# A change to a kernel

A Trainium2 kernel in Tile. Each change is traced through the code before it is run; then its result is given, and at the end why.

## The inputs

From the reference program:

~~~python
D_MODEL = 1024
BATCH = 1
SEQ = 1024
DEPTH = 1
CHUNK = 64
D_MIX = D_MODEL
LRU_WIDTH = D_MIX // 4
LRU_HEADS = 4
LRU_HEAD_DIM = LRU_WIDTH // LRU_HEADS
CONV_WIDTH = 4
LRU_C = 8.0
FOX_WIDTH = D_MIX // 2
FOX_HEAD_DIM = 64
FOX_HEADS = FOX_WIDTH // FOX_HEAD_DIM
Q_BLOCK = 128
RWKV_WIDTH = D_MIX - LRU_WIDTH - FOX_WIDTH
RWKV_HEAD_DIM = 64
RWKV_HEADS = RWKV_WIDTH // RWKV_HEAD_DIM
DECAY_RANK = 32
AAA_RANK = 32
GATE_RANK = 64
N_GROUPS = 4
EXPERTS_PER_GROUP = 4
N_EXPERTS = N_GROUPS * EXPERTS_PER_GROUP
TOP_K = 2
D_EXPERT = 256
NORM_EPS = 1e-6
GN_EPS = 64e-5
LRU_COLS = 2 * LRU_WIDTH
FOX_COLS = 3 * FOX_WIDTH + FOX_HEADS
RWKV_COLS = 3 * RWKV_WIDTH + DECAY_RANK + AAA_RANK + GATE_RANK
D_IN = LRU_COLS + FOX_COLS + RWKV_COLS
kernel_name = 'hybrid_rglru_fox_rwkv7_hiermoe'
~~~

## The kernel

This version passes the check below. Parts that the changes do not touch are left out, as marked.

~~~python
import math
from contextlib import ExitStack
import numpy as np
import concourse.bass as bass
import concourse.tile as tile
from concourse import mybir
from concourse._compat import with_exitstack
F32 = mybir.dt.float32
F16 = mybir.dt.float16
BF16 = mybir.dt.bfloat16
I32 = mybir.dt.int32
AF = mybir.ActivationFunctionType
ALU = mybir.AluOpType
AX = mybir.AxisListType
PSUM = bass.MemoryType.PSUM
DRAM = bass.MemoryType.DRAM
IOA = bass.IndirectOffsetOnAxis
P = 128
S = 1024
D = 1024
NT = S // P
NK = D // P
CH = 64
NCH = S // CH
NE = 16
CAP = 192
EPS = 1e-6
GN_EPS = 64e-5
# ... lines 29 to 34 stand in the diff
_c = 0
for _n, _w in (("mu", 7), ("w0", 2), ("a0", 2), ("kk", 2), ("ka", 2), ("rk", 2), ("lng", 2), ("lnb", 2),
               ("cw", 8), ("cb", 2), ("ba", 2), ("bx", 2), ("lam", 2), ("lg", 2), ("fg", 4), ("g1", 8)):
    PV[_n] = _c
    _c += _w
NPV = _c
BR = {}
_c = 0
for _n, _w in (("g2", 1024), ("fb", 8), ("qn", 64), ("kn", 64), ("gb", 4), ("eb", 16)):
# ... lines 44 to 48 left out
for _n, _w in (("id", 128), ("m0", 192), ("m1", 192), ("tri", 128), ("ones", 128), ("stri", 128), ("tin", 512),
               ("hb", 128), ("b2", 2), ("si", 64), ("iota", 256), ("mq", 128), ("mk", 128), ("tokid", 8),
# ... lines 51 to 55 left out
def hybrid_layer(ctx: ExitStack, tc: tile.TileContext, d, out, dbg=None, stop=99):
    nc = tc.nc
    V, A, G, PE = nc.vector, nc.scalar, nc.gpsimd, nc.tensor
    cnt = [0]
    def T(pool, shape, dt, tag, bufs=None):
        cnt[0] += 1
        kw = {} if bufs is None else {"bufs": bufs}
        return pool.tile(shape, dt, tag=tag, name=f"{tag}_{cnt[0]}", **kw)
    def pool(name, side=None, bufs=1, **kw):
        return tc.tile_pool(name=name, bufs=bufs, side=side, reuse_waits="tile", **kw)
    def dump(name, ap):
        if dbg is not None and name in dbg:
            nc.sync.dma_start(dbg[name], ap)
# ... lines 69 to 79 left out
    py = ctx.enter_context(pool("py"))
    psA = opnp("psA", "right")
    psH = opnp("psH")
    pd = ctx.enter_context(tc.tile_pool(name="pd", bufs=1, space=DRAM))
    def PA():
        return T(psA, [P, 1024], F32, "pa", bufs=2)
# ... lines 86 to 90 left out
    pw = opn("pw")
    pa4 = opn("pa4")
    hT = [T(ph, [P, 2, NK, 512], F16, f"h{k}") for k in range(2)]
    px = opn("px", "right")
    def wload(src):
        st = T(pw, [P, NK, P], F32, "wst", bufs=3)
        nc.sync.dma_start(st, src)
        return st
# ... lines 99 to 108 left out
    def C(n):
        return cf[:, CF[n][0]:CF[n][1]]
    def vec(n, i=0):
        return pv[:, PV[n] + i:PV[n] + i + 1]
    ident = C("id")
# ... lines 114 to 117 left out
    lrw = T(pc, [P, 256], F32, "lrw")
    nc.sync.dma_start(lrw, d["lrw"])
# ... lines 120 to 124 left out
    V.tensor_copy(id16, ident)
    mqb = T(pc, [P, P], BF16, "mqb")
    V.tensor_copy(mqb, C("mq"))
    mkb = T(pc, [P, P], BF16, "mkb")
    V.tensor_copy(mkb, C("mk"))
    idb = T(pc, [P, P], BF16, "idb")
    V.tensor_copy(idb, ident)
    smask = T(pc, [P, NCH, CH], F16, "smask")
    G.memset(smask, 1.0)
    G.memset(smask[:, :, 0:1], 0.0)
    epsb = T(pc, [P, 4], F32, "epsb")
    G.memset(epsb[:, 0:1], EPS)
    G.memset(epsb[:, 1:2], EPS * WS * WS)
    G.memset(epsb[:, 2:3], GN_EPS)
    G.memset(epsb[:, 3:4], 0.0)
    A.activation(epsb[:, 3:4], epsb[:, 3:4], AF.Sqrt)
# ... lines 141 to 148 left out
    def split(src, hi, lo, scale=1.0, eng_hi=None):
        A.activation(hi, src, AF.Copy, scale=scale)
        V.scalar_tensor_tensor(lo, src, scale, hi, op0=ALU.mult, op1=ALU.subtract)
    def inv_sqrt(dst, src, scale, bias, tmp):
        A.activation(tmp, src, AF.Sqrt, scale=scale, bias=bias)
        V.reciprocal(dst, tmp)
    def softplus(dst, u, n, pl, pin=False):
        au = T(pl, [P, n], F32, "sp_a")
        V.tensor_scalar(au, u, -1.0, None, op0=ALU.mult)
        V.tensor_tensor(au, au, u, op=ALU.max)
        e = T(pl, [P, n], F32, "sp_e")
        ex_ = A.activation(e, au, AF.Exp, scale=-1.0)
# ... lines 161 to 163 left out
        V.tensor_scalar(den, e, 2.0, None, op0=ALU.add)
        V.reciprocal(den, den)
        z = T(pl, [P, n], F32, "sp_z")
        V.tensor_tensor(z, e, den, op=ALU.mult)
        z2 = T(pl, [P, n], F32, "sp_z2")
        V.tensor_tensor(z2, z, z, op=ALU.mult)
# ... lines 170 to 174 left out
        V.tensor_tensor(acc, acc, z, op=ALU.mult)
        V.tensor_scalar(den, u, 0.0, None, op0=ALU.max)
        V.tensor_tensor(dst, den, acc, op=ALU.add)
    ss = T(px, [P, NT], F32, "ss1")
    rs = T(px, [P, NT], F32, "rs1")
    for q in range(4):
        dgs = []
        for t in (2 * q, 2 * q + 1):
            xn = T(px, [P, D], F32, "xn", bufs=2)
            A.activation(xn, xts[t], AF.Square, accum_out=ss[:, t:t + 1])
            tm = T(px, [P, 1], F32, "rt", bufs=2)
            inv_sqrt(rs[:, t:t + 1], ss[:, t:t + 1], 1.0 / D, epsb[:, 0:1], tm)
            dg = T(px, [P, P], F32, "dg", bufs=4)
            V.tensor_scalar(dg, ident, rs[:, t:t + 1], None, op0=ALU.mult)
            dgs.append(dg)
        for k2 in range(4):
# ... lines 191 to 196 left out
            for j in range(2):
                k = 2 * k2 + j
                tl = slice((q % 2) * 256, (q % 2) * 256 + 256)
                A.activation(hT[q // 2][:, 0, k, tl], ps[:, j * 256:(j + 1) * 256], AF.Copy, scale=vec("g1", k))
                V.scalar_tensor_tensor(hT[q // 2][:, 1, k, tl], ps[:, j * 256:(j + 1) * 256], vec("g1", k),
                                       hT[q // 2][:, 0, k, tl], op0=ALU.mult, op1=ALU.subtract)
    cls("px", "psH")
    psR = opnp("psR")
    cws = T(pa4, [P, 8], F32, "cws")
    V.tensor_scalar(cws, pv[:, PV["cw"]:PV["cw"] + 8], 1.0 / WS, None, op0=ALU.mult)
    lu = T(pa4, [P, 2], F32, "lu")
    V.tensor_scalar(lu, pv[:, PV["lam"]:PV["lam"] + 2], -1.0, None, op0=ALU.mult)
    spl = T(pa4, [P, 2], F32, "spl")
    softplus(spl, lu, 2, pa4, True)
    p8 = T(pa4, [P, 2], F32, "p8")
    V.tensor_scalar(p8, spl, 8.0, None, op0=ALU.mult)
    m8 = T(pa4, [P, 2], F32, "m8")
    V.tensor_scalar(m8, spl, -8.0, None, op0=ALU.mult)
    def inproj_T(i):
        st = wsts.pop(i) if i in wsts else wload(d["wt"][i])
        w = T(pw, [P, 2, NK, P], F16, "w16", bufs=2)
        split(st, w[:, 0], w[:, 1], WS)
        ps = PA()
        for k in range(NK):
            for wi, hi in ((0, 0), (0, 1), (1, 0)):
# ... lines 222 to 227 stand in the diff
        V.scalar_tensor_tensor(dst[:, 1:], ps[:, 0:S - 1], mu2[:, i:i + 1], dst[:, 1:], op0=ALU.mult, op1=ALU.add)
    pr = opn("pr", "right")
    def RA():
        return T(psR, [P, 1024], F32, "ra", bufs=1)
    def RB():
        return T(psR, [P, 512], F32, "rb", bufs=2)
    def Q(shape=None, dt=F32, bufs=NQ):
        return T(pr, shape or [P, S], dt, "q4", bufs=bufs)
    kri = T(pr, [P, NCH, 3, CH], F32, "kri")
    G.tensor_copy(kri[0:64, :, 1, :], ident[0:64, 0:64].unsqueeze(1).to_broadcast([64, NCH, CH]))
# ... lines 238 to 262 stand in the diff
        A.activation(sg, ps, AF.Sigmoid, bias=vec("w0", ct))
        cum = Q()
        V.tensor_tensor_scan(cum, smask.rearrange("p c t -> p (c t)"), sg, 0.0, op0=ALU.mult, op1=ALU.add)
        gin = sg
        A.activation(gin, cum, AF.Exp, scale=-EXPW)
        gl = T(pr, [P, NCH], F32, "gl")
# ... lines 269 to 295 stand in the diff
        V.tensor_tensor(kk, kk, at, op=ALU.mult)
        for i in range(2):
            V.tensor_tensor(bk[i][:, :, 0, :], c3(kk)[:, 8 * i:8 * i + 8], c3(ginv)[:, 8 * i:8 * i + 8], op=ALU.mult)
        A.activation(at, at, AF.Identity, scale=vec("ka", ct), bias=oka[:, ct:ct + 1])
        V.tensor_tensor(kt_, kt_, at, op=ALU.mult)
        for i in range(2):
            V.tensor_tensor(bk[i][:, :, 1, :], c3(kt_)[:, 8 * i:8 * i + 8], c3(ginv)[:, 8 * i:8 * i + 8], op=ALU.mult)
# ... lines 303 to 316 stand in the diff
                ps = RB()
                for i in range(2):
                    c = 2 * c2 + i
                    PE.matmul(ps[:, i * 192:(i + 1) * 192], bk[c // 8][64 * h:64 * h + 64, c % 8].rearrange("p a b -> p (a b)"),
                              kri[64 * h:64 * h + 64, c].rearrange("p a b -> p (a b)"), start=True, stop=True)
# ... lines 322 to 327 stand in the diff
        for c4 in range(NCH // 4):
            ps = RB()
            for i in range(4):
# ... lines 331 to 357 stand in the diff
        for b in range(2):
            for i in range(2):
                nc.sync.dma_start(tts[i][32 * b:32 * b + 32, :, 32 * b:32 * b + 32],
                                  t1[32 * b + 16 * i:32 * b + 16 * i + 16].rearrange("n m q i -> (m q) n i"))
        tq_ = Q([64, 32, 32])
# ... lines 363 to 383 stand in the diff
            p1 = RB()
# ... lines 385 to 393 stand in the diff
                          start=True, stop=True)
            V.tensor_copy(uc[0:64].rearrange("p h v -> p (h v)"), p2[0:64, 0:P])
# ... lines 396 to 401 stand in the diff
            V.scalar_tensor_tensor(z1, p3[:, 0:P], gl[:, c:c + 1], C("hb"), op0=ALU.mult, op1=ALU.mult)
# ... lines 403 to 445 stand in the diff
            sh = 3 - j
            V.scalar_tensor_tensor(xc[:, sh:], ps[:, 0:S - sh], cws[:, 2 * j + ct:2 * j + ct + 1], xc[:, sh:],
                                   op0=ALU.mult, op1=ALU.add)
    def lru_gates(ct):
        xc = xcs[ct]
        ps = PA()
        mm2(ps, wab[:, ct], xc, 0, P)
        r = rs_[ct] = L()
        A.activation(r, ps, AF.Sigmoid, bias=vec("ba", ct))
        ps = PA()
# ... lines 456 to 461 stand in the diff
        tau = xc
        A.activation(tau, r, AF.Tanh, scale=p8[:, ct:ct + 1])
        A.activation(r, r, AF.Exp, scale=m8[:, ct:ct + 1])
        a2 = L()
        A.activation(a2, r, AF.Square)
        V.scalar_tensor_tensor(tau, a2, 1.0, tau, op0=ALU.add, op1=ALU.mult)
        A.activation(tau, tau, AF.Sqrt)
        V.tensor_tensor(gi, gi, tau, op=ALU.mult)
# ... lines 470 to 515 stand in the diff
    crd = T(pd, [16, S], F16, "crd")
    gqk = T(pc, [P, 64], F32, "gqk")
    V.tensor_tensor(gqk, B("qn"), B("kn"), op=ALU.mult)
    V.tensor_scalar(gqk, gqk, 0.125, None, op0=ALU.mult)
    bia = T(pc, [P, NT, 8], F32, "bia")
    def attn_proj(which, hh, mid=None):
        w = T(pw, [P, 2, NK, 256], F16, "w16", bufs=2)
        for i in range(2):
            st = wload(d["wq"][3 * hh + which][:, :, i * P:(i + 1) * P])
# ... lines 525 to 531 stand in the diff
                for k in range(NK):
# ... lines 533 to 538 stand in the diff
                v1 = T(pa4, [P, 16, 129], F16, "a4", bufs=NL)
                G.memset(v1[:, :, 64:65], 1.0)
                A.activation(v1[:, :, 0:64], p3, AF.Copy, scale=1.0 / WS)
                V.scalar_tensor_tensor(v1[:, :, 65:129], p3, 1.0 / WS, v1[:, :, 0:64], op0=ALU.mult, op1=ALU.subtract)
                nc.sync.dma_start(vd[rows, 4 * hh:4 * hh + 4].rearrange("(t p) h c -> p t (h c)", p=P),
                                  v1.rearrange("p (t h) c -> p t (h c)", t=4))
                continue
            sq = L()
            A.activation(sq, ps, AF.Square)
            s3 = sq.rearrange("p (n v) -> p n v", v=64)
            qss = T(pa4, [P, 3, 16], F32, "qss", bufs=2)
            V.tensor_reduce(qss[:, 0], s3, axis=AX.X, op=ALU.add)
            inv_sqrt(qss[:, 2], qss[:, 0], 1.0 / 64, epsb[:, 1:2], qss[:, 1])
            V.tensor_tensor(s3, p3, qss[:, 2].unsqueeze(2).to_broadcast([P, 16, 64]), op=ALU.mult)
            dst = T(pa4, [P, 16, 2, 64], F16, "a4", bufs=NL)
            if which == 0:
                hi, lo = dst[:, :, 0], dst[:, :, 1]
            else:
                hi, lo = dst[:, :, 1], dst[:, :, 0]
                G.tensor_tensor(s3, s3, gqk.unsqueeze(1).to_broadcast([P, 16, 64]), op=ALU.mult)
            A.copy(hi, s3)
            V.tensor_tensor(lo, s3, hi, op=ALU.subtract)
            dd_ = qd if which == 0 else kd
            nc.sync.dma_start(dd_[rows, 4 * hh:4 * hh + 4].rearrange("(t p) h c -> p t (h c)", p=P),
                              dst.rearrange("p (t h) a b -> p t (h a b)", t=4))
    fst = {}
    def forget1():
        wfs = T(pa4, [P, NK, 8], F32, "wfs")
        nc.sync.dma_start(wfs, d["wf"])
        wf16 = T(pa4, [P, 2, NK, 8], F16, "wf16")
        split(wfs, wf16[:, 0], wf16[:, 1], WS)
        pf_ = PA()
        for t in range(NT):
            for k in range(NK):
                for hi, wi in ((0, 0), (0, 1), (1, 0)):
                    PE.matmul(pf_[:, t * 8:t * 8 + 8], hT[t // 4][:, hi, k, (t % 4) * P:(t % 4) * P + P], wf16[:, wi, k],
                              start=(k == 0 and hi == 0 and wi == 0), stop=(k == NK - 1 and hi == 1))
        u = T(pa4, [P, 64], F32, "fu")
        V.scalar_tensor_tensor(u.rearrange("p (t h) -> p t h", h=8), pf_[:, 0:64].rearrange("p (t h) -> p t h", h=8),
                               -1.0 / WS, B("fb").unsqueeze(1).to_broadcast([P, NT, 8]), op0=ALU.mult, op1=ALU.subtract)
# ... lines 579 to 584 stand in the diff
        PE.matmul(ps[:, 0:64], C("ones"), spf, start=True, stop=True)
        PE.matmul(ps[:, 512:576], C("tri"), spf, start=True, stop=True)
        ex = T(pa4, [P, 64], F32, "ex")
        G.memset(ex[:, 0:8], 0.0)
        for t in range(1, NT):
            V.tensor_tensor(ex[:, 8 * t:8 * t + 8], ex[:, 8 * t - 8:8 * t], ps[:, 8 * t - 8:8 * t], op=ALU.add)
        ncq = T(pa4, [P, NT, 8], F32, "ncq")
        V.tensor_tensor(ncq.rearrange("p t h -> p (t h)"), ps[:, 512:576], ex, op=ALU.add)
        V.tensor_scalar(bia, ncq, PSH, None, op0=ALU.add)
        cst = T(pa4, [P, NT, 8, 2], F16, "cst")
# ... lines 595 to 600 stand in the diff
        for t in range(NT):
            PE.transpose(pst[0:16, t * P:(t + 1) * P], cst[:, t].rearrange("p h r -> p (h r)"), id16)
# ... lines 603 to 620 stand in the diff
    cls("pa4", "pw", "ph")
    po = opn("po")
    def FB(tag, dt=F32, bufs=1):
        t = T(psF, [P, 512], F32, tag, bufs=bufs)
        return t if dt == F32 else t.bitcast(dt)
    KPL = (0, 2, 4, 6, 8, 10)
    KHV = (3, 7)
# ... lines 628 to 634 stand in the diff
    vst = [T(pf, [P, 4, 8, 129], F16, f"v{i}") for i in range(2)]
    ops_, mxs, obs, pvs = {}, {}, {}, {}
    def vload(i):
        nc.scalar.dma_start(vst[i].rearrange("p t h c -> p t (h c)"),
                            vd[512 * i:512 * i + 512].rearrange("(t p) h c -> p t (h c)", p=P))
    def fox_pre(h):
        q3, k1, k2, ql, kh = (T(pf, [P, S], F16, n, bufs=b) for n, b in (("q3", 3), ("k1", 3), ("k2", 2), ("ql", 2), ("kh", 3)))
        nc.sync.dma_start(q3, qd[:, h, :], transpose=True)
# ... lines 643 to 653 left out
    def fox_max(h, qt):
        q3, k1 = ops_[h][0:2]
        n = (qt + 1) * P
        for i, s0 in enumerate(range(0, n, 512)):
# ... lines 658 to 662 left out
            V.tensor_reduce(mxs[h][:, i, qt:qt + 1], sp, axis=AX.X, op=ALU.max)
    def fox_shift(h):
# ... lines 665 to 667 left out
        G.memset(mst[:, :, 0:2], 64.0)
        V.tensor_scalar(mst[:, :, 2], mx, -1.0 / 64, None, op0=ALU.mult)
        V.scalar_tensor_tensor(mst[:, :, 3], mx, -1.0 / 64, mst[:, :, 2], op0=ALU.mult, op1=ALU.subtract)
        ps = FB("m", F16, bufs=NM)
        for t in range(NT):
            PE.transpose(ps[64:68, t * P:(t + 1) * P], mst[:, t], id16)
        A.copy(ops_[h][0][64:68, :], ps[64:68, :])
    SEGS = [(0, kt) for kt in range(4)] + [(1, kt) for kt in range(NT)]
    def fox_av(h, seg):
        i, kt = SEGS[seg]
        q3, _, k2, ql, kh = ops_[h]
# ... lines 679 to 688 left out
        A.activation(pfx, sp, AF.Exp, bias=bia[:, kt, h:h + 1])
# ... lines 690 to 694 left out
        elif seg in KHP:
            G.tensor_scalar(pth, pfx, 1.0, 1.0, op0=ALU.mult, op1=ALU.mult)
        else:
            A.activation(pth, sp, AF.Exp, bias=bia[:, kt, h:h + 1])
        (G if seg in KPL else V).tensor_tensor(ptl, pfx, pth, op=ALU.subtract)
    def fox_pv(h, seg):
# ... lines 701 to 707 left out
        for qt in range(s0 // P, s1 // P):
            j = qt % 4
            qs = slice(qt * P - s0, (qt + 1) * P - s0)
# ... lines 711 to 715 left out
        if kt == 4 * i + 3:
            o4 = ob[:, 0:260].rearrange("p (j v) -> p j v", v=65)
            rl = T(pf, [P, 4], F32, "rl", bufs=2)
            V.reciprocal(rl, o4[:, :, 64])
            oh_ = oal[i][:, :, h * 64:(h + 1) * 64]
            V.tensor_tensor(oh_, o4[:, :, 0:64], rl.unsqueeze(2).to_broadcast([P, 4, 64]), op=ALU.mult)
            osq = T(pf, [P, 4, 64], F32, "osq", bufs=2)
            G.tensor_tensor(osq, oh_, oh_, op=ALU.mult)
            V.tensor_reduce(oss[:, 4 * i:4 * i + 4, h], osq, axis=AX.X, op=ALU.add)
    def wload_o(i):
        w = T(po, [P, 2, 2, D], F16, f"wo{i}")
        for j in range(2):
            st = T(po, [P, D], F32, "wos", bufs=2)
            nc.sync.dma_start(st, d["wo"][i][:, j])
            split(st, w[:, 0, j], w[:, 1, j], WS)
# ... lines 731 to 734 left out
    xpd = T(pd, [S, D], F32, "xpd")
    def partial():
        for t in range(NT):
            qs = slice(t * P, (t + 1) * P)
            xp = T(po, [P, D], F32, "xp", bufs=2)
            nc.sync.dma_start(xp, d["x"][qs, :])
            for hf in range(2):
                ps = FB("op", bufs=NOP)
                cs = slice(hf * 512, hf * 512 + 512)
                for k in (0, 1, 6, 7):
                    for yi, wi in ((0, 0), (0, 1), (1, 0)):
                        PE.matmul(ps, yT[k][:, yi, qs], wo[k // 2][:, wi, k % 2, cs],
                                  start=(k == 0 and yi == 0 and wi == 0), stop=(k == 7 and yi == 1))
                        yield
                V.scalar_tensor_tensor(xp[:, cs], ps, 1.0 / WS, xp[:, cs], op0=ALU.mult, op1=ALU.add)
            nc.sync.dma_start(xpd[qs, :], xp)
    with tc.manual_schedule(engines={mybir.EngineType.PE}):
        fill = partial()
# ... lines 753 to 760 left out
        for u in range(len(units) + LAG):
            if u < len(units):
# ... lines 763 to 773 left out
                if u >= FST:
                    for _ in range(FIL[i]):
                        next(fill, None)
            if u >= LAG:
                fox_pv(*units[u - LAG])
        for _ in fill:
            pass
# ... lines 781 to 784 left out
    for tq in range(2):
        ts = slice(4 * tq, 4 * tq + 4)
        V.tensor_reduce(orr[:, 0, ts], oss[:, ts], axis=AX.X, op=ALU.add)
        inv_sqrt(orr[:, 2, ts], orr[:, 0, ts], 1.0 / 512, epsb[:, 0:1], orr[:, 1, ts])
        dgs = []
        for ti in range(4):
            dg = T(pf, [P, P], F32, "odg", bufs=4)
            V.tensor_scalar(dg, ident, orr[:, 2, 4 * tq + ti:4 * tq + ti + 1], None, op0=ALU.mult)
            dgs.append(dg)
        for c in range(4):
# ... lines 795 to 798 left out
            qs = slice(tq * 512, (tq + 1) * 512)
            A.activation(y[:, 0, qs], ps, AF.Copy, scale=vec("fg", c))
            V.scalar_tensor_tensor(y[:, 1, qs], ps, vec("fg", c), y[:, 0, qs], op0=ALU.mult, op1=ALU.subtract)
# ... lines 802 to 810 left out
    def wexp(e):
        r = []
        for i in range(3):
            st = T(pe, [P, 2048], F32, "est", bufs=2)
            src = d["wgu"][e, i].rearrange("p k c -> p (k c)") if i < 2 else d["wdn"][e].rearrange("p k c -> p (k c)")
            nc.sync.dma_start(st, src)
            w = T(pe, [P, 2, 2048], F16, "e16", bufs=NEW)
            split(st, w[:, 0], w[:, 1], WS)
# ... lines 819 to 827 left out
    V.tensor_copy(stri16, C("stri"))
    one16 = T(pt, [P, P], F16, "one16")
    V.tensor_copy(one16, C("ones"))
    zt = T(po, [P, D], F32, "xp", bufs=2)
    G.memset(zt, 0.0)
    nc.sync.dma_start(out[S:S + P, :], zt)
    nc.sync.dma_start(out[S + P:S + CAP, :], zt[0:CAP - P])
    td = T(pd, [S, 2 * D], F16, "td")
    lg = T(pt, [P, NT, 20], F32, "lg")
    s2 = T(pt, [P, 3, NT], F32, "s2")
    for t in range(NT):
        qs = slice(t * P, (t + 1) * P)
        ps = PA()
        order = (2, 3, 4, 5)
        for k in order:
            for yi, wi in ((0, 0), (0, 1), (1, 0)):
                for hf in range(2):
                    PE.matmul(ps[:, hf * 512:(hf + 1) * 512], yT[k][:, yi, qs], wo[k // 2][:, wi, k % 2, hf * 512:(hf + 1) * 512],
# ... lines 846 to 852 left out
        A.activation(tf, x1, AF.Square, accum_out=s2[:, 0, t:t + 1])
        inv_sqrt(s2[:, 2, t:t + 1], s2[:, 0, t:t + 1], 1.0 / D, epsb[:, 0:1], s2[:, 1, t:t + 1])
        V.scalar_tensor_tensor(tf, x1, s2[:, 2, t:t + 1], g2b, op0=ALU.mult, op1=ALU.mult)
        t16 = T(pt, [P, 2, D], F16, "t16", bufs=2)
        A.copy(t16[:, 0], tf)
        V.tensor_tensor(t16[:, 1], tf, t16[:, 0], op=ALU.subtract)
        nc.sync.dma_start(td[qs, :], t16.rearrange("p a b -> p (a b)"))
        tT = T(pt, [P, 2, NK, P], F16, "tT", bufs=2)
        for i in range(2):
# ... lines 862 to 864 left out
            if i == 0:
                A.copy(tT[:, i].rearrange("p k c -> p (k c)"), ps)
            else:
                V.tensor_copy(tT[:, i].rearrange("p k c -> p (k c)"), ps)
        ps = PO("lg")
# ... lines 870 to 875 left out
    dump("lg", lg)
    def bc(ap, n):
        return ap.unsqueeze(2).to_broadcast([P, NT, n])
# ... lines 879 to 881 left out
    d4 = C("d4").unsqueeze(1).to_broadcast([P, NT, 4])
    def first_max(vals):
        m = R(NT)
        V.tensor_reduce(m, vals, axis=AX.X, op=ALU.max)
        eq = R(NT, 4)
        V.tensor_tensor(eq, vals, bc(m, 4), op=ALU.is_equal)
        V.tensor_tensor(eq, eq, d4, op=ALU.mult)
        em = R(NT)
        V.tensor_reduce(em, eq, axis=AX.X, op=ALU.max)
        V.tensor_tensor(eq, eq, bc(em, 4), op=ALU.is_equal)
# ... lines 892 to 895 left out
    V.tensor_tensor(gx, gl_, bc(gm, 4), op=ALU.subtract)
    A.activation(gx, gx, AF.Exp)
    gp = R(NT)
    V.tensor_reduce(gp, gx, axis=AX.X, op=ALU.add)
    es4 = R(NT, 4, 4)
    for g in range(4):
        V.tensor_tensor(es4[:, :, g], lg[:, :, 4 + 4 * g:8 + 4 * g], sel[:, :, g:g + 1].to_broadcast([P, NT, 4]), op=ALU.mult)
    es = R(NT, 4)
    V.tensor_reduce(es, es4.rearrange("p t g e -> p t e g"), axis=AX.X, op=ALU.add)
    m1, o1 = first_max(es)
    e2 = R(NT, 4)
    V.scalar_tensor_tensor(e2, o1, -1e30, es, op0=ALU.mult, op1=ALU.add)
    m2, o2 = first_max(e2)
    dd = R(NT)
    V.tensor_tensor(dd, m2, m1, op=ALU.subtract)
    A.activation(dd, dd, AF.Exp)
    w1 = R(NT)
    V.scalar_tensor_tensor(w1, dd, 1.0, gp, op0=ALU.add, op1=ALU.mult)
    V.reciprocal(w1, w1)
    V.tensor_scalar(w1, w1, 4096.0, None, op0=ALU.mult)
    w2 = R(NT)
    V.tensor_tensor(w2, w1, dd, op=ALU.mult)
    oe = R(NT, 4)
    V.tensor_tensor(oe, o1, o2, op=ALU.add)
    we = R(NT, 4)
    V.tensor_tensor(o1, o1, bc(w1, 4), op=ALU.mult)
    V.tensor_tensor(o2, o2, bc(w2, 4), op=ALU.mult)
    V.tensor_tensor(we, o1, o2, op=ALU.add)
    M = R(NT, NE)
    W = R(NT, NE)
    for g in range(4):
        sg_ = sel[:, :, g:g + 1].to_broadcast([P, NT, 4])
        V.tensor_tensor(M[:, :, 4 * g:4 * g + 4], oe, sg_, op=ALU.mult)
        G.tensor_tensor(W[:, :, 4 * g:4 * g + 4], we, sg_, op=ALU.mult)
# ... lines 930 to 932 left out
    ps = PO("lg")
    PE.matmul(ps[:, 0:P], one16, Mf, start=True, stop=True)
    exc = R(NT + 1, NE)
    G.memset(exc[:, 0], 0.0)
    for t in range(NT):
        V.tensor_tensor(exc[:, t + 1], exc[:, t], ps[:, t * NE:(t + 1) * NE], op=ALU.add)
    ps = PO("lg")
# ... lines 940 to 944 left out
    V.tensor_tensor(posm, pos, M, op=ALU.mult)
# ... lines 946 to 949 left out
    G.tensor_copy(iota16, C("iota"))
    info = T(pk, [P, NT, NE, 5], F16, "info")
    G.tensor_copy(info[:, :, :, 0], C("tokid").unsqueeze(2).to_broadcast([P, NT, NE]))
    G.memset(info[:, :, :, 4], 1.0)
    V.tensor_copy(info[:, :, :, 1], W)
    V.tensor_tensor(W, W, info[:, :, :, 1], op=ALU.subtract)
    V.tensor_copy(info[:, :, :, 2], W)
    V.tensor_tensor(info[:, :, :, 3], W, info[:, :, :, 2], op=ALU.subtract)
    nmx = T(pk, [P, 1], F32, "nmx")
    V.tensor_reduce(nmx, exc[:, NT], axis=AX.X, op=ALU.max)
    rds = T(pk, [P, 8], F32, "rds")
    V.tensor_tensor(rds, nmx.to_broadcast([P, 8]), C("lim"), op=ALU.is_gt)
    nr = T(pk, [P, 1], F32, "nr")
    V.tensor_reduce(nr, rds, axis=AX.X, op=ALU.add)
    nri = T(pk, [P, 1], I32, "nri")
    V.tensor_copy(nri, nr)
    dump("posm", posm)
# ... lines 967 to 973 left out
    def table(e0, n):
        ps = PM("tb")
        for j in range(n):
            e = e0 + j
            oh = T(pm, [P, NT, 256], F16, "oh", bufs=2)
            V.tensor_tensor(oh, pos16[:, :, e:e + 1].to_broadcast([P, NT, 256]),
                            iota16.unsqueeze(1).to_broadcast([P, NT, 256]), op=ALU.is_equal)
# ... lines 981 to 998 left out
        V.tensor_tensor(s3, s3, C("trash").unsqueeze(1).to_broadcast([P, n, 2]), op=ALU.mult)
        V.tensor_tensor(s_, s_, tb[:, :, 0], op=ALU.add)
        V.tensor_scalar(s3[:, :, 1], s3[:, :, 1], 2.0, C("half"), op0=ALU.mult, op1=ALU.add)
        si = T(pm, [P, 8], I32, "si", bufs=2)
        V.tensor_copy(si[:, 0:2 * n], s_)
        return ww, gi, si
    def expert(e, j, tab):
        ww, gi, si = tab
        w = wexp(e)
        g1 = T(pm, [P, 2 * D], F16, "g1", bufs=2)
        G.indirect_dma_start(g1, None, td, IOA(ap=gi[:, 2 * j:2 * j + 1], axis=0), bounds_check=S - 1)
        g2 = T(pm, [64, 2 * D], F16, "g2", bufs=2)
        G.indirect_dma_start(g2, None, td, IOA(ap=gi[0:64, 2 * j + 1:2 * j + 2], axis=0), bounds_check=S - 1)
        tg = T(pm, [P, 2, NK, CAP], F16, "tg", bufs=2)
        for i in range(2):
            for q in range(2):
# ... lines 1015 to 1021 left out
                if q == 0:
                    A.copy(dst, ps[:, 0:4 * CAP])
# ... lines 1024 to 1035 left out
        A.activation(sg, pg[0][:, 0:2 * CAP], AF.Silu, scale=1.0 / WS)
        V.scalar_tensor_tensor(sg, pg[1][:, 0:2 * CAP], 1.0 / WS, sg, op0=ALU.mult, op1=ALU.mult)
        hd = T(pm, [P, 2, 2, CAP], F16, "hd", bufs=2)
        A.copy(hd[:, 0].rearrange("p f c -> p (f c)"), sg)
        V.tensor_tensor(hd[:, 1].rearrange("p f c -> p (f c)"), sg, hd[:, 0].rearrange("p f c -> p (f c)"), op=ALU.subtract)
# ... lines 1041 to 1043 left out
        for f in range(2):
            for hi, wi in ((0, 0), (0, 1), (1, 0)):
                st, sp = (f == 0 and hi == 0 and wi == 0), (f == 1 and hi == 1)
                for hf in range(2):
                    PE.matmul(pa_[:, hf * 512:(hf + 1) * 512], hd[:, hi, f, 0:P], wd[:, wi, f, hf * 512:(hf + 1) * 512],
                              start=st, stop=sp)
        for f in range(2):
            for hi, wi in ((0, 0), (0, 1), (1, 0)):
                st, sp = (f == 0 and hi == 0 and wi == 0), (f == 1 and hi == 1)
                for hf in range(2):
                    PE.matmul(pb_[64 * hf:64 * hf + 64, :], hd[:, hi, f, P:CAP], wd[:, wi, f, hf * 512:(hf + 1) * 512],
                              start=st, stop=sp)
        ya = T(pm, [P, D], F32, "ya", bufs=2)
        A.activation(ya, pa_, AF.Copy, scale=ww[:, 2 * j:2 * j + 1])
        yb = T(pm, [P, 512], F32, "yb", bufs=2)
        V.tensor_scalar(yb, pb_, ww[:, 2 * j + 1:2 * j + 2], None, op0=ALU.mult)
        G.indirect_dma_start(out, IOA(ap=si[:, 2 * j:2 * j + 1], axis=0), ya, None, compute_op=ALU.add,
                             bounds_check=S + CAP - 1)
        G.indirect_dma_start(out2, IOA(ap=si[:, 2 * j + 1:2 * j + 2], axis=0), yb, None, compute_op=ALU.add,
# ... lines 1063 to 1077 left out
def _const():
    i = np.arange(P)
    j = np.arange(CH)
# ... lines 1081 to 1084 left out
    jj = i % CH
    strict = (jj[:, None] < j[None, :]).astype(np.float32)
    incl = (jj[:, None] <= j[None, :]).astype(np.float32)
    one = np.ones((P, CH), np.float32)
    put("m0", np.concatenate([strict, one, incl], 1))
    put("m1", np.concatenate([strict, incl, one], 1))
    put("tri", (i[:, None] <= i[None, :]))
    put("ones", 1.0)
    put("stri", (i[:, None] < i[None, :]))
    tin = np.zeros((P, 16, 32), np.float32)
    for q in range(2):
        for m in range(16):
            tin[64 * q:64 * q + 64, m, 2 * m + q] = 1.0
    put("tin", tin.reshape(P, 512))
    put("hb", (i[:, None] // CH == i[None, :] // CH))
    put("b2", (i[:, None] // CH == np.arange(2)[None, :]))
    put("si", (jj[:, None] == j[None, :]))
# ... lines 1102 to 1106 left out
    put("trash", np.stack([S + i, S + P + i % CH], 1))
    put("half", (i // CH)[:, None])
    put("lim", np.array([CAP * (r + 1) if CAP * (r + 1) < S else 2 * S for r in range(8)])[None, :])
    return c
def _pack(inp):
# ... lines 1112 to 1116 left out
    for ct in range(2):
# ... lines 1118 to 1138 left out
    for n, k in (("w0", "rwkv_w0"), ("a0", "rwkv_a0"), ("kk", "rwkv_kk"), ("ka", "rwkv_ka"), ("rk", "rwkv_rk"),
                 ("lng", "rwkv_ln_g"), ("lnb", "rwkv_ln_b"), ("cw", "conv_w"), ("cb", "conv_b"), ("ba", "lru_ba"),
# ... lines 1141 to 1146 left out
    o["lrw"] = f(np.concatenate([a["rwkv_w2"][0], a["rwkv_a2"][0], a["rwkv_g2"][0]], 0))
# ... lines 1148 to 1163 left out
def kernel(**inputs):
    import concourse.bacc as _bacc
    from concourse.bass_utils import run_bass_kernel_spmd as _run
# ... lines 1167 to 1176 left out
~~~

## The check

Each version is built for the chip and then run in the instruction-level simulator with its race detector on. The run must end, and the outputs must be finite and agree with the reference within bounds. A version can fail by a data race, a semaphore race, a deadlock, NaN or inf, wrong values, a read of memory that it has not written, or a refusal by the build. The simulator fills memory that was never written with NaN and refuses most reads of bytes that still belong to an earlier tile. Tile gives a tile its slot at its first write; tiles of one tag take their slots in the order in which the code first writes them, while other ready work may be reordered; a deadlock over slots is found when the kernel is built.

## Change 1, to the kernel above

~~~diff
--- before.py
+++ after.py
@@ -29,6 +29,9 @@
 EXPW = math.exp(-0.5)
 WS = 256.0
 NQ = 8
+WC = 0.75
+WT = 36.0
+HPO = 3000
 NEW = 7
 PSH = 12.0 * math.log(2.0)
 PV = {}
@@ -222,6 +225,7 @@
                 for hf in range(2):
                     PE.matmul(ps[:, hf * 512:(hf + 1) * 512], w[:, wi, k, :], hT[hf][:, hi, k, :],
                               start=(k == 0 and wi == 0 and hi == 0), stop=(k == NK - 1 and wi == 1))
+                    yield 0.213
         return ps
     def shifted(ps, i, dst):
         A.activation(dst, ps, AF.Copy, scale=omu[:, i:i + 1])
@@ -238,25 +242,41 @@
     G.tensor_copy(kri[64:128, :, 2, :], ident[64:128, 64:128].unsqueeze(1).to_broadcast([64, NCH, CH]))
     zbd = [T(pr, [P, 2, CH], F32, f"zbd{i}") for i in range(2)]
     lr = Q()
-    shifted(inproj_T(0), 0, lr)
-    A.activation(lr[0:32], lr[0:32], AF.Tanh)
-    A.activation(lr[64:128], lr[64:128], AF.Sigmoid)
     def mm2(ps, lhsT, rhs_t, lo, hi):
         for hf in range(2):
             PE.matmul(ps[:, hf * 512:(hf + 1) * 512], lhsT, rhs_t[lo:hi, hf * 512:(hf + 1) * 512], start=True, stop=True)
     def c3(ap):
         return ap.rearrange("p (c t) -> p c t", c=NCH)
-    def rwkv_in(ct):
+    def low_rank():
+        ps = yield from inproj_T(0)
+        shifted(ps, 0, lr)
+        A.activation(lr[0:32], lr[0:32], AF.Tanh)
+        A.activation(lr[64:128], lr[64:128], AF.Sigmoid)
+    def rwkv_in(ct, res):
         kt_ = T(pr, [P, S], F32, "kraw")
-        shifted(inproj_T(1 + 3 * ct), 1 + 3 * ct, kt_)
+        ps = yield from inproj_T(1 + 3 * ct)
+        shifted(ps, 1 + 3 * ct, kt_)
         rt_ = T(pr, [P, S], F32, "rraw")
-        shifted(inproj_T(2 + 3 * ct), 2 + 3 * ct, rt_)
+        ps = yield from inproj_T(2 + 3 * ct)
+        shifted(ps, 2 + 3 * ct, rt_)
         vt_ = T(pr, [P, CH + S], F32, "vt")
         G.memset(vt_[:, 0:CH], 0.0)
-        shifted(inproj_T(3 + 3 * ct), 3 + 3 * ct, vt_[:, CH:])
-        return kt_, rt_, vt_
+        ps = yield from inproj_T(3 + 3 * ct)
+        shifted(ps, 3 + 3 * ct, vt_[:, CH:])
+        res[ct] = kt_, rt_, vt_
     def rwkv(ct, kt_, rt_, vt_):
         cs = slice(ct * P, (ct + 1) * P)
+        kk = Q()
+        A.activation(kk, kt_, AF.Copy, scale=vec("kk", ct))
+        sq = Q()
+        A.activation(sq, kk, AF.Square)
+        ps = RA()
+        mm2(ps, C("hb"), sq, 0, P)
+        rnb = sq
+        V.tensor_scalar(rnb, ps, 1e-24, None, op0=ALU.max)
+        A.activation(rnb, rnb, AF.Sqrt)
+        V.reciprocal(rnb, rnb)
+        yield 1.8
         ps = RA()
         mm2(ps, lrw[0:32, cs], lr, 0, 32)
         sg = Q()
@@ -269,27 +289,12 @@
         G.tensor_copy(gl, c3(gin)[:, :, CH - 1])
         ginv = cum
         A.activation(ginv, cum, AF.Exp, scale=EXPW)
+        yield 1.6
         ps = RA()
         mm2(ps, lrw[32:64, cs], lr, 32, 64)
         at = Q()
         A.activation(at, ps, AF.Sigmoid, bias=vec("a0", ct))
-        kk = Q()
-        A.activation(kk, kt_, AF.Copy, scale=vec("kk", ct))
-        sq = Q()
-        A.activation(sq, kk, AF.Square)
-        pn = RB()
-        for t in range(NT):
-            PE.matmul(pn[:, 2 * t:2 * t + 2], sq[:, t * P:(t + 1) * P], C("b2"), start=True, stop=True)
-        rn = T(pr, [P, 16], F32, "rn")
-        A.activation(rn, pn[:, 0:16], AF.Sqrt)
-        V.tensor_scalar(rn, rn, 1e-12, None, op0=ALU.max)
-        V.reciprocal(rn, rn)
-        rnb = sq
-        G.tensor_copy(rnb.rearrange("p (a b) -> p a b", b=64), rn.unsqueeze(2).to_broadcast([P, 16, 64]))
-        ps = RA()
-        for t in range(NT):
-            PE.matmul(ps[:, t * P:(t + 1) * P], rnb[:, t * P:(t + 1) * P], ident, start=True, stop=True)
-        V.tensor_tensor(kk, kk, ps, op=ALU.mult)
+        V.tensor_tensor(kk, kk, rnb, op=ALU.mult)
         bk = [Q([P, 8, 2, CH]) for _ in range(2)]
         V.tensor_tensor(kri[:, :, 0, 1:], c3(kk)[:, :, 1:], c3(gin)[:, :, 0:CH - 1], op=ALU.mult)
         G.tensor_copy(kri[:, :, 0, 0:1], c3(kk)[:, :, 0:1])
@@ -303,14 +308,7 @@
         V.tensor_tensor(kri[0:64, :, 2, :], c3(rt_[0:64]), c3(gin[0:64]), op=ALU.mult)
         V.tensor_tensor(kri[64:128, :, 1, :], c3(rt_[64:128]), c3(gin[64:128]), op=ALU.mult)
         V.scalar_tensor_tensor(rt_, rt_, vec("rk", ct), kt_, op0=ALU.mult, op1=ALU.mult)
-        ps = RA()
-        for hf in range(2):
-            PE.matmul(ps[:, hf * 512:(hf + 1) * 512], C("hb"), rt_[:, hf * 512:(hf + 1) * 512], start=True, stop=True)
-        bv = Q()
-        V.tensor_tensor(bv, vt_[:, CH:], ps, op=ALU.mult)
-        if ct == 0:
-            dump("gin0", gin)
-            dump("bv0", bv)
+        yield 13.5
         ma = T(pr, [P, NCH, 2, 3, CH], F32, "ma")
         for c2 in range(NCH // 2):
             for h in range(2):
@@ -322,6 +320,29 @@
                 V.tensor_tensor(ma[:, 2 * c2:2 * c2 + 2, h].rearrange("p c a b -> p c (a b)"),
                                 ps[:, 0:384].rearrange("p (c n) -> p c n", c=2),
                                 C(f"m{h}").unsqueeze(1).to_broadcast([P, 2, 192]), op=ALU.mult)
+                yield 0.2
+        mch = ma.rearrange("p c h s t -> p (c h) s t")
+        ai = Q([P, 32, 32])
+        for b in range(2):
+            V.transpose(ai[32 * b:32 * b + 32], mch[32 * b:32 * b + 32, :, 0, 32 * b:32 * b + 32].rearrange("p n t -> p t n"))
+        A.copy(ai[64:128], ai[0:64])
+        tmp_ = Q([P, 2, 16, 32])
+        tm, tp = tmp_[:, 0], tmp_[:, 1]
+        G.tensor_copy(tm.rearrange("p m i -> p (m i)"), C("tin"))
+        for j in range(31):
+            mj = j // 2 + 1
+            n = 31 - j
+            V.tensor_tensor(tp[:, 0:mj, 0:n], ai[:, j + 1:32, j].unsqueeze(1).to_broadcast([P, mj, n]),
+                            tm[:, 0:mj, j:j + 1].to_broadcast([P, mj, n]), op=ALU.mult)
+            V.tensor_tensor(tm[:, 0:mj, j + 1:32], tm[:, 0:mj, j + 1:32], tp[:, 0:mj, 0:n], op=ALU.subtract)
+        t1 = T(pd, [64, 16, 2, 32], F32, "t1", bufs=2)
+        for q in range(2):
+            nc.sync.dma_start(t1[:, :, q, :], tm[64 * q:64 * q + 64])
+        yield 0.3
+        ps = RA()
+        mm2(ps, C("hb"), rt_, 0, P)
+        bv = Q()
+        V.tensor_tensor(bv, vt_[:, CH:], ps, op=ALU.mult)
         uv = [Q([P, 8, 2, CH]) for _ in range(2)]
         for i in range(2):
             G.memset(uv[i][0:64], 0.0)
@@ -331,27 +352,7 @@
                 c = 4 * c4 + i
                 PE.transpose(ps[:, i * P:(i + 1) * P], vt_[:, c * CH:c * CH + P], ident)
             A.copy(uv[c4 // 2][64:128, 4 * (c4 % 2):4 * (c4 % 2) + 4].rearrange("p c h v -> p (c h v)"), ps[64:128, :])
-        if ct == 0:
-            pass
-        a1 = T(pd, [2, 32, 32, 32], F32, "a1", bufs=2)
-        mch = ma.rearrange("p c h s t -> p (c h) s t")
-        for b in range(2):
-            nc.sync.dma_start(a1[b].rearrange("n j t -> j n t"), mch[32 * b:32 * b + 32, :, 0, 32 * b:32 * b + 32])
-        ai = Q([P, 32, 32])
-        for q in range(2):
-            nc.sync.dma_start(ai[64 * q:64 * q + 64].rearrange("p j t -> p (j t)"), a1.rearrange("b n j t -> (b n) (j t)"))
-        tmp_ = Q([P, 2, 16, 32])
-        tm, tp = tmp_[:, 0], tmp_[:, 1]
-        G.tensor_copy(tm.rearrange("p m i -> p (m i)"), C("tin"))
-        for j in range(31):
-            mj = j // 2 + 1
-            n = 31 - j
-            V.tensor_tensor(tp[:, 0:mj, 0:n], ai[:, j:j + 1, j + 1:32].to_broadcast([P, mj, n]),
-                            tm[:, 0:mj, j:j + 1].to_broadcast([P, mj, n]), op=ALU.mult)
-            V.tensor_tensor(tm[:, 0:mj, j + 1:32], tm[:, 0:mj, j + 1:32], tp[:, 0:mj, 0:n], op=ALU.subtract)
-        t1 = T(pd, [64, 16, 2, 32], F32, "t1", bufs=2)
-        for q in range(2):
-            nc.sync.dma_start(t1[:, :, q, :], tm[64 * q:64 * q + 64])
+            yield 0.5
         tts = [Q([64, 16, 64]) for _ in range(2)]
         for x_ in tts:
             G.memset(x_, 0.0)
@@ -363,21 +364,45 @@
         t11, qt = tq_[0:32], tq_
         for i in range(2):
             V.transpose(t11[:, 16 * i:16 * i + 16], tts[i][0:32, :, 0:32])
+        yield WT
         ps = RA()
         for n in range(32):
             PE.matmul(ps[32:64, n * 32:(n + 1) * 32], mch[0:32, n, 0, 32:64], t11[:, n, :], start=True, stop=True)
         A.copy(qt[32:64].rearrange("p n i -> p (n i)"), ps[32:64, :])
+        yield 1.5
         ps = RA()
         for n in range(32):
             PE.matmul(ps[0:32, n * 32:(n + 1) * 32], qt[32:64, n, :], tts[n // 16][32:64, n % 16, 32:64], start=True, stop=True)
         for i in range(2):
             A.activation(tts[i][0:32, :, 32:64], ps[0:32, 512 * i:512 * i + 512].rearrange("p (n i) -> p n i", n=16), AF.Copy, scale=-1.0)
-        if ct == 0:
-            dump("ma0", ma)
-            dump("kri0", kri)
         og = Q([P, NCH, CH])
+        on = [Q([P, 8, 2, CH]) for _ in range(2)]
+        for i in range(2):
+            G.memset(on[i][0:64, :, 0], 0.0)
+            G.memset(on[i][64:128, :, 1], 0.0)
         for z in zbd:
             G.memset(z, 0.0)
+        yps = RA()
+        st = T(pr, [P, 3, NCH], F32, "gnst")
+        osq = T(pr, [P, 4, CH], F32, "osq", bufs=1)
+        def norm4(g):
+            g4 = slice(4 * g, 4 * g + 4)
+            V.tensor_reduce(st[:, 0, g4], og[:, g4], axis=AX.X, op=ALU.add)
+            A.activation(st[:, 1, g4], st[:, 0, g4], AF.Copy, scale=-1.0 / CH)
+            V.tensor_tensor(og[:, g4], og[:, g4], st[:, 1, g4].unsqueeze(2).to_broadcast([P, 4, CH]), op=ALU.add)
+            A.activation(osq, og[:, g4], AF.Square)
+            V.tensor_reduce(st[:, 0, g4], osq, axis=AX.X, op=ALU.add)
+            inv_sqrt(st[:, 2, g4], st[:, 0, g4], 1.0 / CH, epsb[:, 2:3], st[:, 1, g4])
+            o8 = slice(4 * (g % 2), 4 * (g % 2) + 4)
+            for h in range(2):
+                os_ = slice(64 - 64 * h, 128 - 64 * h)
+                V.tensor_tensor(on[g // 2][os_, o8, h, :], og[os_, g4], st[os_, 2, g4].unsqueeze(2).to_broadcast([64, 4, CH]),
+                                op=ALU.mult)
+        def out4(g):
+            for c in range(4 * g, 4 * g + 4):
+                PE.matmul(yps[:, c * CH:(c + 1) * CH], on[c // 8][:, c % 8].rearrange("p h v -> p (h v)"), C("si"),
+                          start=True, stop=True)
+        yield 1.5
         for c in range(NCH):
             z0, z1 = (z.rearrange("p h v -> p (h v)") for z in (zbd[c % 2], zbd[(c + 1) % 2]))
             mc, uc = ma[:, c], uv[c // 8][:, c % 8]
@@ -385,9 +410,12 @@
             for h in range(2):
                 PE.matmul(p1[0:64, h * CH:(h + 1) * CH], mc[:, h, 0, :], uc[:, h, :], start=(h == 0), stop=False,
                           skip_group_check=True)
+            if c:
+                yield WC
             PE.matmul(p1[0:64, 0:P], kri[:, c, 0, :], z0, start=False, stop=True, skip_group_check=True)
             npv = T(pr, [64, P], F32, "npv", bufs=2)
             V.tensor_scalar(npv, p1[0:64, 0:P], -1.0, None, op0=ALU.mult)
+            yield WC
             p2 = RB()
             for h in range(2):
                 PE.matmul(p2[0:64, h * CH:(h + 1) * CH], tts[c // 8][:, 2 * (c % 8) + h, :], npv[:, h * CH:(h + 1) * CH],
@@ -396,6 +424,7 @@
             p3 = RB()
             PE.matmul(p3[:, 0:P], kri[:, c, 1:3, :].rearrange("p a b -> p (a b)"), z0, start=True, stop=False,
                       skip_group_check=True)
+            yield WC
             for h in range(2):
                 PE.matmul(p3[:, h * CH:(h + 1) * CH], mc[:, h, 1:3, :].rearrange("p a b -> p (a b)"), uc[:, h, :],
                           start=False, stop=(h == 1), skip_group_check=True)
@@ -403,43 +432,31 @@
             for h in range(2):
                 os_ = slice(64 - 64 * h, 128 - 64 * h)
                 A.copy(og[os_, c, :], p3[os_, h * CH:(h + 1) * CH])
-        st = T(pr, [P, 3, NCH], F32, "gnst")
-        V.tensor_reduce(st[:, 0], og, axis=AX.X, op=ALU.add)
-        A.activation(st[:, 1], st[:, 0], AF.Copy, scale=-1.0 / CH)
-        V.tensor_tensor(og, og, st[:, 1].unsqueeze(2).to_broadcast([P, NCH, CH]), op=ALU.add)
-        sq = Q([P, NCH, CH])
-        A.activation(sq, og, AF.Square)
-        V.tensor_reduce(st[:, 0], sq, axis=AX.X, op=ALU.add)
-        inv_sqrt(st[:, 2], st[:, 0], 1.0 / CH, epsb[:, 2:3], st[:, 1])
-        on = [Q([P, 8, 2, CH]) for _ in range(2)]
+            if c % 4 == 3:
+                norm4(c // 4)
+            if c % 4 == 2 and c > 4:
+                out4(c // 4 - 1)
+        gps = [RB(), RB()]
+        yield 6.0
+        out4(3)
+        yr = Q()
         for i in range(2):
-            G.memset(on[i][0:64, :, 0], 0.0)
-            G.memset(on[i][64:128, :, 1], 0.0)
-            for h in range(2):
-                os_ = slice(64 - 64 * h, 128 - 64 * h)
-                cs8 = slice(8 * i, 8 * i + 8)
-                V.tensor_tensor(on[i][os_, :, h, :], og[os_, cs8], st[os_, 2, cs8].unsqueeze(2).to_broadcast([64, 8, CH]),
-                                op=ALU.mult)
-        ps = RA()
-        for c in range(NCH):
-            PE.matmul(ps[:, c * CH:(c + 1) * CH], on[c // 8][:, c % 8].rearrange("p h v -> p (h v)"), C("si"), start=True, stop=True)
-        yr = Q()
-        A.activation(yr, ps, AF.Identity, scale=vec("lng", ct), bias=vec("lnb", ct))
+            hs_ = slice(512 * i, 512 * i + 512)
+            A.activation(yr[:, hs_], yps[:, hs_], AF.Identity, scale=vec("lng", ct), bias=vec("lnb", ct))
         V.tensor_tensor(yr, yr, bv, op=ALU.add)
-        ps = RA()
-        mm2(ps, lrw[64:128, cs], lr, 64, 128)
-        V.tensor_tensor(yr, yr, ps, op=ALU.mult)
-        dump(f"yc{ct}", yr)
         y = T(py, [P, 2, S], F16, f"y{6 + ct}")
+        for i in range(2):
+            hs_ = slice(512 * i, 512 * i + 512)
+            PE.matmul(gps[i], lrw[64:128, cs], lr[64:128, hs_], start=True, stop=True)
+            V.tensor_tensor(yr[:, hs_], yr[:, hs_], gps[i], op=ALU.mult)
         yT[6 + ct] = y
         split(yr, y[:, 0], y[:, 1])
-    rwkv(0, *rwkv_in(0))
     NL = 6
     def L():
         return T(pa4, [P, S], F32, "a4", bufs=NL)
     xcs, gis, rs_, ges, hss = {}, {}, {}, {}, {}
     def lru_x(ct):
-        ps = inproj_T(7 + ct)
+        ps = yield from inproj_T(7 + ct)
         xc = xcs[ct] = L()
         A.activation(xc, ps, AF.Identity, scale=cws[:, 6 + ct:7 + ct], bias=vec("cb", ct))
         for j in range(3):
@@ -456,6 +473,7 @@
         mm2(ps, wxb[:, ct], xc, 0, P)
         gi = gis[ct] = L()
         A.activation(gi, ps, AF.Sigmoid, bias=vec("bx", ct))
+        yield 3.4
     def lru_scan(ct):
         xc, r, gi = xcs[ct], rs_[ct], gis[ct]
         V.tensor_tensor(gi, gi, xc, op=ALU.mult)
@@ -470,46 +488,31 @@
         hss[ct] = a2
         V.tensor_tensor_scan(a2, r, gi, 0.0, op0=ALU.mult, op1=ALU.add)
     def lru_out(ct):
-        ps = inproj_T(9 + ct)
+        ps = yield from inproj_T(9 + ct)
         r = rs_[ct]
         A.activation(r, ps, AF.Gelu_apprx_tanh, scale=1.0 / WS)
         V.tensor_tensor(hss[ct], hss[ct], r, op=ALU.mult)
-    lrs = T(pa4, [P, NT], F32, "lrs")
-    ltm = T(pa4, [P, NT], F32, "ltm")
-    def lru_n1():
-        pn = PA()
+    def lru_norm():
         sqs = []
         for ct in range(2):
             sq = L()
             A.activation(sq, hss[ct], AF.Square)
             sqs.append(sq)
-        for t in range(NT):
+        ps = PA()
+        for hf in range(2):
+            hs_ = slice(512 * hf, 512 * hf + 512)
             for ct in range(2):
-                PE.matmul(pn[:, t:t + 1], sqs[ct][:, t * P:(t + 1) * P], C("ones")[:, 0:1], start=(ct == 0), stop=(ct == 1))
-        inv_sqrt(lrs, pn[:, 0:NT], 1.0 / 256, epsb[:, 0:1], ltm)
+                PE.matmul(ps[:, hs_], C("ones"), sqs[ct][:, hs_], start=(ct == 0), stop=(ct == 1))
         rb = sqs[0]
-        G.tensor_copy(rb.rearrange("p (t c) -> p t c", t=NT), lrs.unsqueeze(2).to_broadcast([P, NT, P]))
-        return rb
-    def lru_n2(rb):
-        ps = PA()
-        for t in range(NT):
-            PE.matmul(ps[:, t * P:(t + 1) * P], rb[:, t * P:(t + 1) * P], ident, start=True, stop=True)
+        A.activation(rb, ps, AF.Sqrt, scale=1.0 / 256, bias=epsb[:, 0:1])
+        V.reciprocal(rb, rb)
         for ct in range(2):
-            V.tensor_tensor(hss[ct], hss[ct], ps, op=ALU.mult)
+            V.tensor_tensor(hss[ct], hss[ct], rb, op=ALU.mult)
             y = T(py, [P, 2, S], F16, f"y{ct}")
             yT[ct] = y
             A.activation(y[:, 0], hss[ct], AF.Copy, scale=vec("lg", ct))
             V.scalar_tensor_tensor(y[:, 1], hss[ct], vec("lg", ct), y[:, 0], op0=ALU.mult, op1=ALU.subtract)
-    lru_x(0)
-    lru_x(1)
-    lru_gates(0)
-    lru_scan(0)
-    lru_gates(1)
-    lru_scan(1)
-    lru_out(0)
-    lru_out(1)
-    in1 = rwkv_in(1)
-    rwkv(1, *in1)
+        yield 3.4
     qd = T(pd, [S, 8, P], F16, "qd")
     kd = T(pd, [S, 8, P], F16, "kd")
     vd = T(pd, [S, 8, 129], F16, "vd")
@@ -525,7 +528,7 @@
             split(st, w[:, 0, :, i * P:(i + 1) * P], w[:, 1, :, i * P:(i + 1) * P], WS)
         for tq in range(2):
             if tq and mid is not None:
-                mid()
+                yield from mid()
             ps = PA()
             for ti in range(4):
                 t = 4 * tq + ti
@@ -533,6 +536,7 @@
                     for hi, wi in ((0, 0), (0, 1), (1, 0)):
                         PE.matmul(ps[:, ti * 256:(ti + 1) * 256], hT[t // 4][:, hi, k, (t % 4) * P:(t % 4) * P + P],
                                   w[:, wi, k], start=(k == 0 and hi == 0 and wi == 0), stop=(k == NK - 1 and hi == 1))
+                        yield 0.107
             rows = slice(512 * tq, 512 * tq + 512)
             p3 = ps.rearrange("p (n v) -> p n v", v=64)
             if which == 2:
@@ -579,6 +583,7 @@
         spf = T(pa4, [P, 64], F32, "spf")
         softplus(spf, u, 64, pa4)
         fst["spf"] = spf
+        yield 4.0
     def forget2():
         spf = fst["spf"]
         ps = PA()
@@ -595,6 +600,7 @@
         V.tensor_scalar(cst[:, :, :, 0], ncq, 1.0 / 64, None, op0=ALU.mult)
         V.scalar_tensor_tensor(cst[:, :, :, 1], ncq, 1.0 / 64, cst[:, :, :, 0], op0=ALU.mult, op1=ALU.subtract)
         fst["cst"] = cst
+        yield 0.2
     def forget3():
         cst = fst["cst"]
         pst = PA().bitcast(F16)[:, 0:S]
@@ -603,18 +609,45 @@
         crow = T(pa4, [16, S], F16, "crow")
         V.tensor_copy(crow, pst[0:16, :])
         nc.sync.dma_start(crd, crow)
-    rb_ = {}
-    def m1():
-        rb_[0] = lru_n1()
-    def m2():
-        lru_n2(rb_[0])
-    attn_proj(0, 0, m1)
-    attn_proj(1, 0, m2)
-    forget1()
-    attn_proj(2, 0, forget2)
-    attn_proj(0, 1, forget3)
-    attn_proj(1, 1)
-    attn_proj(2, 1)
+        yield 0.5
+    ins = {}
+    def dense():
+        yield from low_rank()
+        yield from rwkv_in(0, ins)
+        yield from lru_x(0)
+        yield from lru_x(1)
+        yield from lru_gates(0)
+        lru_scan(0)
+        yield from lru_out(0)
+        yield from lru_gates(1)
+        lru_scan(1)
+        yield from lru_out(1)
+        yield from rwkv_in(1, ins)
+        yield from attn_proj(0, 0, lru_norm)
+        yield from attn_proj(1, 0, forget1)
+        yield from attn_proj(2, 0, forget2)
+        yield from attn_proj(0, 1, forget3)
+        yield from attn_proj(1, 1)
+        yield from attn_proj(2, 1)
+    with tc.manual_schedule(engines={mybir.EngineType.PE}):
+        dn = dense()
+        def fill(t):
+            while t > 0:
+                c = next(dn, None)
+                if c is None:
+                    return
+                t -= c
+        for ct in range(2):
+            while ct not in ins:
+                fill(0.1)
+            rw = rwkv(ct, *ins[ct])
+            while True:
+                with tc.high_priority(offset=HPO):
+                    w = next(rw, None)
+                if w is None:
+                    break
+                fill(w)
+        fill(1e9)
     cls("psA", "psR", "pr")
     pf = opn("pf", "right")
     psF = opnp("psF")
@@ -628,7 +661,7 @@
     KHP = ()
     MAXO = (0, 1, 2, 3, 4, 5, 6, 7)
     SHI = 10
-    LAG, FST = 2, 16
+    LAG, FST = 3, 16
     FIL = (2, 2, 3, 3, 2, 2, 2, 2, 2, 2, 3, 3)
     NSB, NM, NO, NOP = 3, 2, 1, 2
     oal = [T(pf, [P, 4, 512], F32, f"oal{i}") for i in range(2)]
~~~

### Trace

1. The hunks, in order.
- Constants `WC`, `WT`, `HPO` are added; `NQ = 8` stays.
- `inproj_T` becomes a generator that yields after each matmul pair. It uses `PA()` (tag `pa`, 2 slots of 2 banks).
- `low_rank` and `rwkv_in` become generators; results go to `res[ct]`.
- The key norm uses `C("hb")` into `RA()` (tag `ra`, 1 slot), then max, Sqrt and reciprocal in `sq`.
- `bv` moves after the triangular solve. The DRAM bounce `a1` gives way to `V.transpose` into `ai`, and the `tp` product indexes `ai[:, j+1:32, j]`.
- `on` (two `q4` tiles), `yps`, `st` and `osq` are set up before the chunk loop; `norm4`/`out4` run inside it.
- `gps` holds two `rb` tiles, and the tail is split by halves.
- The LRU parts become generators; `lru_norm` replaces `lru_n1`/`lru_n2`.
- `attn_proj` and the forget functions yield. A PE manual schedule interleaves `dense()` with `rwkv`. `LAG` becomes 3.

2. Is every name bound before the generators run? `dn = dense()` is created after `L`, `qd`, `kd`, `vd`, `crd`, `gqk`, `bia`, `fst` and `ins`. `while ct not in ins: fill(0.1)` drives `low_rank` and then `rwkv_in(0)`, so `lr` is traced before the first `rwkv` reads it. For ct=1 the same loop lets `rwkv(1)` start only once `rwkv_in(1)` has ended. Names close.

3. Is the key norm still right? `hb` is 1 where both indices lie in the same 64-row head, so `hb.T @ sq` gives every row its head's sum at each time. Clamping at 1e-24 before the root equals clamping the root at 1e-12. The DVE instruction has one PSUM input and writes SBUF. The values agree.

4. Does the new transpose give the solver the same numbers? Input `mch[32b:32b+32, :, 0, 32b:32b+32]` has partition j and free (n, t), rearranged to (t, n). Block t has partition j and column n, and becomes partition n and column j. So `ai[32b+n, t, j]` holds A[j, t]. The old tile held `ai[n, j, t]`, read at `[j, j+1:32]`; the new read is `[j+1:32, j]`, the same element. For j=0: mj=1, n=31. For j=15: mj=8, n=16. For j=30: mj=16, n=1, reading `ai[:, 31:32, 30]`. The upper 64 partitions come from `A.copy(ai[64:128], ai[0:64])`. All 64 matrix rows exist because (c h) gives n=32 in each b. This one closes.

5. PSUM room: `pa` 2x2 banks, `ra` 1x2 banks, `rb` 2x1 bank, 8 in total, unchanged. Does `yps`, held through the loop, block another `ra` user? Its first write is `out4(0)` at c=6, then `out4(1)` at c=10, `out4(2)` at c=14 and `out4(3)` after the loop. No `RA()` is called between; the gate product now goes to `gps` in `rb`, first written after `out4(3)`. Dense work uses only `pa`. The `ra` tag closes.

6. `a4` with 6 slots: after the two `lru_x`, xc0 and xc1 are live; `lru_gates(0)` adds r0 and gi0, and the scan adds a2, 5 live. After `lru_out(0)` xc1 and hss0 remain; r1, gi1 and a2 bring 5. `lru_norm` holds hss0, hss1 and two squares, 4. An attention half adds at most two. No shortage.

7. `q4` with 8 slots, first part of `rwkv(0)` in first-write order: lr, kk, sq, sg, cum, at, bk0, bk1. That is 8 before any release, and sq ends at `V.tensor_tensor(kk, kk, rnb...)`. Then kk, at, cum and sg end with the `kri`, `kt_` and `bk` products, and bk0/bk1 end with the `ma` matmuls. ai, tmp_, bv, uv0, uv1, tts0, tts1 follow: with lr that is 8. ai ends with the `tp` products and tmp_ with the `t1` DMAs, neither depending on tts; tq_ takes a freed slot. The tag fits so far.

8. `q4` at the chunk loop. Which tiles still have later readers? lr (gate product, `lr[64:128, hs_]`), bv (`V.tensor_tensor(yr, yr, bv...)`), uv0 (chunks 0 to 7), uv1 (chunks 8 to 15), tts0 (`tts[c // 8]`, chunks 0 to 7), tts1 (8 to 15). That is 6. tq_ ends with the second block product. The next code lines that write the tag are `G.memset(on[i][0:64, :, 0], 0.0)` for i=0 and i=1. These take slots 7 and 8, and both tiles are read by `out4` matmuls: on0 to `out4(1)`, on1 to `out4(3)`. `og = Q(...)` is called earlier, but its first write is `A.copy(og[os_, c, :], p3[...])` at c=0, after those memsets. It is the ninth live tile.

9. Can one of the eight end before og is written? uv0 and tts0 end with chunk 7, the earliest; on0 needs `norm4(0)`, which reads og. bv ends at the tail and lr only in `rwkv(1)`; uv1, tts1 and on1 end later than chunk 7. So og's first write waits for chunk 7. Does chunk 7 get there without og? The `rb` tiles rotate over two slots: p1(0) slot 0, p2(0) slot 1, p3(0) slot 0, p1(1) slot 1, p2(1) slot 0. p3(0) is read by `A.copy(og[...])`, so its slot is not released, and p2(1) never gets it. Chunk 1 stalls and chunk 7 is never reached. The cycle is og <- uv0/tts0 <- chunk 7 <- p2(1) <- p3(0) <- og.

10. Would the other first-write order help? With og before on1, og is the eighth and on1's memset waits for chunk 7, after which uv0 frees a slot; on1 is needed first by `norm4(2)` at c=11. That order would live, but the code writes on1 first and same-tag first writes keep code order. In the old code `og` was written alone here (7 live), and `on` came after the loop, when uv and tts had ended. The count of 9 against `NQ = 8` therefore arises from this hunk.

11. Remaining places. `norm4` writes og, st and osq for four chunks already copied, and the zero halves of `on` are the complement of the halves it fills. `LAG = 3` touches rotation whose tile lines are left out; it cannot be settled here. The interleaved PE order does not alter step 9, since no dense tile uses `q4` or `rb`.

12. Forecast: arithmetic, transposes and PSUM use hold up. The slot count on `q4` fails on every schedule that keeps first-write order, so the build should report a deadlock over slots at the first `og` write of `rwkv(0)`. The possible lag effect ranks below it.

Verdict before the run: it deadlocks (chance of passing: 5 in 100).

### Result

The version deadlocked.

~~~text
DeadlockException: Deadlock detected!
Tile q4_180_1288 (needed by I-1341, InstTensorCopy from kernel.py::434) is waiting for a slot of tag 'q4' of pool 'pr' (bufs=8); all of that tag's slots are held by q4_152_959, q4_153_961, q4_154_962, q4_159_1001, q4_160_1002, q4_181_1289, q4_182_1290, q4_84_396.
Tile w16_259_1878 (needed by I-1881, InstActivation from kernel.py::153) is waiting for a slot of tag 'w16' of pool 'pw' (bufs=2); all of that tag's slots are held by w16_192_1333, w16_210_1464.
Tile rb_198_1372 (needed by I-1373, InstMatmult from kernel.py::411) is waiting for a slot of tag 'rb' of pool 'psR' (bufs=2); all of that tag's slots are held by rb_189_1322, rb_197_1361.
Tile wst_309_2463 (needed by I-2464, InstDMACopy from kernel.py::100) is waiting for a slot of tag 'wst' of pool 'pw' (bufs=3); all of that tag's slots are held by wst_260_1879, wst_261_1883, wst_308_2459.
If the tiles on a line above must be live at the same time, raise bufs= for their tag or give some of them another tag.
  line 1206, in kernel: with tile.TileContext(nc) as tc:
~~~

## Trying a fix

Steps 8 and 9 found this fault: `q4_180` is `og`, first written by the copy of chunk 0, and the eight holders are `lr`, `bv`, two `uv`, two `tts` and both `on` tiles. `rb_198` is the stalled p2(1). Zeroing `on[1]` after chunk 7, once `uv[0]` and `tts[0]` have ended, leaves `og` a slot within `NQ = 8`.

~~~diff
--- before.py
+++ after.py
@@ -378,7 +378,8 @@
         og = Q([P, NCH, CH])
         on = [Q([P, 8, 2, CH]) for _ in range(2)]
-        for i in range(2):
+        def zero_on(i):
             G.memset(on[i][0:64, :, 0], 0.0)
             G.memset(on[i][64:128, :, 1], 0.0)
+        zero_on(0)
         for z in zbd:
             G.memset(z, 0.0)
@@ -433,4 +434,6 @@
                 os_ = slice(64 - 64 * h, 128 - 64 * h)
                 A.copy(og[os_, c, :], p3[os_, h * CH:(h + 1) * CH])
+            if c == 7:
+                zero_on(1)
             if c % 4 == 3:
                 norm4(c // 4)
~~~

The chunk loop now starts with lr, bv, two uv, two tts, on0 and og, exactly eight. on1 waits for chunk 7, which no longer needs it, and is first read after norm4(2) at chunk 11. No SBUF is added, and yr finds ended tiles at the tail. The count has no spare slot, and the first deadlock may hide another in the interleaved PE order, or a fault behind LAG = 3 in left-out lines; those are the main risks. Chance of passing: 77 in 100.

The patched version passed the check.

The run confirms that `q4` fits within `NQ = 8` once `zero_on(1)` runs at `c == 7`; on a chip the patched version was not run. The patch cures the fault and gives up only the early clearing of `on[1]`. "`rb_198` is the stalled p2(1)" is false: `npv` is created between p1 and p2, and the message names I-1373 at line 411, the p1 matmul, so the adjacent `rb_197` and `rb_198` are p3(1) and p1(2).

## Why change 1 failed

By the stated check, a tile takes its slot at its first write, in code order within a tag. The first write of a ninth tile waits until one of the eight has ended. Here both `on` tiles were first written before the loop, which left no slot for `og`, and none of the eight could end before `og` was written, since the earliest ends need chunk 7. Before the change, `og` was written with seven tiles live, and `on` was first written after the loop, when the `uv` and `tts` tiles had ended.

On a chip. The build stops while the instructions are being ordered, so no program exists and nothing reaches a chip.

The trace in hindsight. The forecast was right, decided by steps 8 and 9: nine live `q4` tiles against 8 slots.

Step 9 is false in detail: "p2(1) never gets it. Chunk 1 stalls". p3(0) pins one `rb` slot, and p1, p2 and p3 of chunk 1 pass through the other. Both slots are then held by the p3 tiles of chunks 0 and 1, and the stall is at p1(2).

Step 1 says `inproj_T` yields "after each matmul pair"; `yield 0.213` stands inside the `hf` loop, after each matmul. It also says "The LRU parts become generators"; `lru_scan` has no yield and stays a plain function. Step 11 says "no dense tile uses `q4`"; `low_rank` writes lr, a `q4` tile. Step 7 counts "8 before any release"; sq is last read by `V.tensor_tensor(kk, kk, rnb, op=ALU.mult)`, which stands before the first write of bk0, so seven of those tiles need to be live at once. Its conclusion that the tag fits there is not affected.

Step 10 said that og before on1 would live. The patched version writes them in that order and passes. The `LAG` doubt of step 11 rested on left-out lines; the patched version keeps `LAG = 3`, so the check accepts it there.

To carry over. When a change moves a tile's first write earlier or its last use later, recount the live tiles of its tag at each first write in that span, including those inside a loop. Where a tile finds no free slot, check whether one of the holders can end without waiting, directly or through other tiles, for that tile's own first write.
